# A change to a kernel

A Trainium2 kernel in raw Bass. Each change is traced through the code before it is run; then its result is given, and at the end why.

## The inputs

From the reference program:

~~~python
D_MODEL = 1024
BATCH = 1
SEQ = 256
DEPTH = 2
CHUNK = 64
Q_BLOCK = 128
HEAD_DIM = 64
RMS_EPS = 1e-6
A_HEADS = 4
A_V_DIM = 2 * HEAD_DIM
B_HEADS = 8
IDX_HEADS = 4
IDX_DIM = HEAD_DIM
TOPK_MAX = 256
C_HEADS = D_MODEL // HEAD_DIM
C_LEFT_CHUNKS = 8
C_BAND = (C_LEFT_CHUNKS + 1) * CHUNK
C_REL_CLIP = 128
T5_BUCKETS = 32
T5_MAX_DIST = 1024
T5_HEADS = A_HEADS + B_HEADS
N_GROUPS = 4
EXPERTS_PER_GROUP = 8
N_EXPERTS = N_GROUPS * EXPERTS_PER_GROUP
EXPERT_TOPK = 2
D_EXPERT = D_MODEL // 2
N_EVEN = (DEPTH + 1) // 2
N_ODD = DEPTH // 2
AB_WIDTHS = (A_HEADS * 2 * HEAD_DIM, A_HEADS * 2 * HEAD_DIM, A_HEADS * A_V_DIM,
             B_HEADS * HEAD_DIM, HEAD_DIM, HEAD_DIM, IDX_HEADS * IDX_DIM, IDX_DIM, IDX_HEADS)
AB_SPLITS = tuple(sum(AB_WIDTHS[:i + 1]) for i in range(len(AB_WIDTHS) - 1))
AB_IN = sum(AB_WIDTHS)
AB_OUT = A_HEADS * A_V_DIM + B_HEADS * HEAD_DIM
NEG = -1e30
kernel_name = "hybrid_chunk_causal_diff_dsa_band_hmoe"
def setup_inputs(seed: int = 0) -> dict:
    key = jax.random.key(seed)
    ks = jax.random.split(key, 20)
    f32 = jnp.float32
    def nrm(k, shape, fan_in):
        return jax.random.normal(k, shape, f32) * (fan_in ** -0.5)
    def gain(k, shape):
        return 1.0 + 0.02 * jax.random.normal(k, shape, f32)
    return {
        "x": jax.random.normal(ks[0], (BATCH, SEQ, D_MODEL), f32),
        "t5_bias": 0.2 * jax.random.normal(ks[1], (T5_BUCKETS, T5_HEADS), f32),
        "ln_mix": gain(ks[2], (DEPTH, D_MODEL)),
        "ln_ffn": gain(ks[3], (DEPTH, D_MODEL)),
        "ln_final": gain(ks[4], (D_MODEL,)),
        "ab_w_in": nrm(ks[5], (N_EVEN, D_MODEL, AB_IN), D_MODEL),
        "ab_w_out": nrm(ks[6], (N_EVEN, AB_OUT, D_MODEL), AB_OUT),
        "diff_lambda": 0.1 * jax.random.normal(ks[7], (N_EVEN, 4, HEAD_DIM), f32),
        "diff_subln": gain(ks[8], (N_EVEN, A_V_DIM)),
        "c_w_in": nrm(ks[9], (N_ODD, D_MODEL, 3 * C_HEADS * HEAD_DIM), D_MODEL),
        "c_w_out": nrm(ks[10], (N_ODD, C_HEADS * HEAD_DIM, D_MODEL), C_HEADS * HEAD_DIM),
        "c_rel_bias": 0.2 * jax.random.normal(ks[11], (N_ODD, 2 * C_REL_CLIP + 1, C_HEADS), f32),
        "moe_w_rg": nrm(ks[12], (DEPTH, D_MODEL, N_GROUPS), D_MODEL),
        "moe_b_rg": 0.01 * jax.random.normal(ks[13], (DEPTH, N_GROUPS), f32),
        "moe_w_re": nrm(ks[14], (DEPTH, D_MODEL, N_EXPERTS), D_MODEL),
        "moe_b_re": 0.01 * jax.random.normal(ks[15], (DEPTH, N_EXPERTS), f32),
        "moe_w_gate": nrm(ks[16], (DEPTH, N_EXPERTS, D_MODEL, D_EXPERT), D_MODEL),
        "moe_w_up": nrm(ks[17], (DEPTH, N_EXPERTS, D_MODEL, D_EXPERT), D_MODEL),
        "moe_w_down": nrm(ks[18], (DEPTH, N_EXPERTS, D_EXPERT, D_MODEL), D_EXPERT),
    }
def setup_inputs(seed=0):
    import zlib
    import numpy as np
    out = dict(_drawn_inputs(seed))
    spreads = {}
    factors = {'ln_final': 2.867, 'moe_b_rg': 7.136, 'moe_b_re': 2.922}
    for name, (base, spread) in spreads.items():
        noise = np.random.default_rng([zlib.crc32(name.encode()), seed]).standard_normal(out[name].shape)
        drawn = base * np.exp(spread * noise) if base else spread * noise
        out[name] = __import__('jax').numpy.asarray(drawn.astype(out[name].dtype))
    for name, factor in factors.items():
        out[name] = (out[name] * factor).astype(out[name].dtype)
    return out
~~~

## The kernel

This version passes the check below. Parts that the changes do not touch are left out, as marked.

~~~python
from contextlib import ExitStack
import numpy as np
import concourse.bass as bass
from concourse import mybir
FP32 = mybir.dt.float32
INT32 = mybir.dt.int32
ALU = mybir.AluOpType
ACT = mybir.ActivationFunctionType
AX = mybir.AxisListType
P = 128
SEQ, D, DEPTH = 256, 1024, 2
NT = SEQ // P
NK = D // P
# ... lines 14 to 19 left out
BUCKETS = 32
# ... lines 21 to 25 left out
F = D // 2
NF = F // P
# ... lines 28 to 34 left out
SLOT_W = NK * CW
OUT_CHUNKS = D * NK // SLOT_W
KPC = NK // OUT_CHUNKS
AT_ONCE = 2
SLOTS = P // AT_ONCE
PAIRS = EXPERTS // AT_ONCE
MAX_PASSES = SEQ // SLOTS
# ... lines 42 to 44 left out
UP_CHUNKS = 4
KPU = NK // UP_CHUNKS
CHUNKS = 2 * UP_CHUNKS + NF
BL = SEQ + P - 1
BW = BL + 1
PICKS = NT * AT_ONCE
# ... lines 51 to 53 left out
PLACES = CHUNKS + OUT_CHUNKS
# ... lines 55 to 57 left out
ROUND = PLACES // (PLACES - CHUNKS)
KEPT = ROUND - 1
def once(i, c):
    return c - OUT_CHUNKS if i == KEPT and 0 <= c - OUT_CHUNKS < ONCE else None
def place_of(i, c):
    return (i * CHUNKS + c - (ONCE if (i, c) >= (KEPT, OUT_CHUNKS) else 0)) % PLACES
# ... lines 64 to 66 left out
def loads(layer, i, c):
    p = signal_of(i, c)
    mixer = p < IN_CHUNKS[layer] or p >= CHUNKS
    return mixer + sum(once(*n) is None and signal_of(*n) == p and (n[0] < 2 or place_of(*n) == p) for n in
                       [divmod(m, CHUNKS) for m in range(i * CHUNKS + c + 1)])
def left_at(p):
    return 2 * ROUND * CHUNKS - 1 - max(m for m in range(2 * ROUND * CHUNKS) if place_of(*divmod(m, CHUNKS)) == p)
def used_before(i, c):
    p = place_of(i, c)
    return 1 + max(m for m in range(i * CHUNKS + c) if once(*divmod(m, CHUNKS)) is None and place_of(*divmod(m, CHUNKS)) == p)
# ... lines 77 to 88 left out
def events(layer):
    out, step = [], 0
    for pos, c in enumerate(ORDER[layer]):
        for quarter in range(4):
# ... lines 93 to 95 left out
            if layer == 0:
                if (c, quarter) == SPREAD_AFTER:
                    out.append(("spread", None, None))
                if (c, quarter) in INDEX_AFTER:
                    out.append(("index", INDEX_AFTER[c, quarter], None))
            if (c, quarter) in STEP_AFTER[layer]:
                out.append(("step", step, None))
                step += 1
    return out + [("step", n, None) for n in range(step, UNITS + FLUSH)]
OUT_ORDER = ([4, 5, 6, 7, 0, 1, 2, 3], [0, 1, 2, 3, 4, 5, 6, 7])
EARLY = 4
OUT_BANK = (6, 7, 4, 5)
GATHER_BANK = ((0, 1, 2, 3), (6, 7, 4, 5))
PER_BANK = 2
AREA = SLOTS * (AT_ONCE + 1)
# ... lines 111 to 116 stand in the diff
def by_dve(layer, pos):
    return ORDER[layer][pos] in BY_DVE[layer]
def copies(layer, pos):
    return sum(by_dve(layer, n) == by_dve(layer, pos) for n in range(pos + 1))
def build(nc, x, x_turned, gain0, t5, ln_mix, ln_ffn, ln_final, ab_in, ab_out, lam, subln, c_in, c_out, rel,
          w_rg, b_rg, w_re, b_re, w_gate, w_up, w_down, consts, hot_t5, hot_rel, out):
    ctx = ExitStack()
    with ctx:
        def sb(name, shape, dt=FP32):
            return ctx.enter_context(nc.sbuf_tensor(name, shape, dt))
        def sem(name):
            return ctx.enter_context(nc.semaphore(name))
        def per_layer(name):
            return [sem(f"{name}{l}") for l in range(DEPTH)]
# ... lines 131 to 138 left out
        br_gain = sb("br_gain", [P, DEPTH * ROUTES + DEPTH * NK])
        br = br_gain[:, 0:DEPTH * ROUTES].rearrange("p (l n) -> p l n", l=DEPTH)
# ... lines 141 to 143 left out
        PS = ctx.enter_context(nc.psum_tensor("PS", [P, 8, 512], FP32))
        bounce = nc.dram_tensor("bounce", [DEPTH, C_HEADS, BW], FP32, kind="Internal")
        wo = places[:, CHUNKS:PLACES, :].rearrange("p c (k n) -> p c k n", n=D)
# ... lines 147 to 152 left out
        ident = kon[:, 0:P]
        before = kon[:, P:2 * P]
# ... lines 155 to 182 left out
        pickw = at(3584, NT, AT_ONCE * SLOTS)
        pickT = at(3840, NT, P)
# ... lines 185 to 187 left out
        hid = at(4608, F)
        hidT = gain_att[:, SLOT_W:SLOT_W + F].rearrange("p (a b) -> p a b", a=NF)
# ... lines 190 to 193 left out
        late, both, early = (at(5066 + 2 * j, NT) for j in range(3))
        rd_g, re_g, rd_e, re_e = (rsm[:, o:o + NT * n].rearrange("p (t n) -> p t n", t=NT)
                                  for o, n in ((0, GROUPS), (8, GROUPS), (16, PER_GROUP), (32, PER_GROUP)))
        now, now_w = (drop0[:, o:o + NT * AT_ONCE].rearrange("p (t n) -> p t n", t=NT) for o in (0, 4))
        now_slots = drop0[:, 8:8 + SLOTS]
# ... lines 199 to 209 left out
        half = sm[:, 4:12]
# ... lines 211 to 218 left out
        gain_col = br_gain[:, DEPTH * ROUTES:DEPTH * ROUTES + DEPTH * NK]
# ... lines 220 to 233 left out
        def slot(i, c, e):
            w = SLOT_W // AT_ONCE
            return at((5120, 1536)[e], w) if once(i, c) == 0 else whole(i, c)[:, e * w:(e + 1) * w]
        s_x, s_kon, s_half = [sem(f"x_in{t}") for t in range(NT)], sem("consts_in"), sem("half_set")
        s_tab, s_lamin = sem("tables_in"), sem("lambda_in")
        s_vec, s_vecsb, s_vecout, s_z = sem("bias_rows"), sem("bias_rows_sb"), sem("bias_rows_out"), per_layer("bias_raw_in")
        s_xt, s_gcol, s_half0 = [sem(f"xt_in{j}") for j in range(2)], sem("gain_column_in"), sem("first_block_half")
        s_xud, s_xua, s_xs = sem("x_gained_dve"), sem("x_gained_act"), sem("x_scaled")
        s_dg, s_rb, s_rbs = sem("rstd_diagonal"), sem("rstd_rows"), sem("rstd_rows_sb")
        s_known = sem("counts_copied")
        s_hturn, s_hgain = sem("h_turned"), sem("h_gained")
        s_gain, s_ss, s_ms, s_rs, s_xn = sem("gain_in"), sem("squares"), sem("mean_sq"), sem("rstd"), sem("normed")
        s_turn, s_td, s_ta = sem("turned"), sem("turned_dve"), sem("turned_act")
        s_place = [[sem(f"loaded{l}_{p}") for p in range(PLACES)] for l in range(DEPTH)]
        s_once = [sem(f"once_{n}") for n in range(ONCE)]
        s_proj, s_pa, s_pd = per_layer("projected"), per_layer("proj_act"), per_layer("proj_dve")
        s_is, s_ir, s_drop = sem("index_scores"), sem("index_relu"), sem("selection")
        s_sc, s_sr, s_lo, s_ex, s_co = sem("scored"), sem("scores_read"), sem("logits"), sem("exped"), sem("combined")
        s_tp, s_pt, s_pv, s_out = sem("p_turned"), sem("pT_ready"), sem("pv_done"), per_layer("out_read")
        s_vb, s_spread, s_twice = sem("values_b_ready"), sem("spread"), sem("keys_twice")
        s_ssa, s_msa, s_rsa = sem("a_squares"), sem("a_mean_sq"), sem("a_rstd")
        s_lexp, s_lred = sem("lambda_exp"), sem("lambda_sums")
        s_sub, s_od = sem("sub_normed"), per_layer("out_projected")
        s_h = sem("residual")
        s_wr, s_br = per_layer("router_in"), sem("router_bias_in")
        s_lg, s_rd, s_re, s_ch, s_rk = (sem("route_logits"), sem("route_diff"), sem("route_exp"), sem("chosen"), sem("ranked"))
        s_go = per_layer("routed")
        s_used = per_layer("chunks_used")
        s_now, s_pk, s_pw = per_layer("columns_copied"), sem("picked"), per_layer("pick_weighted")
        s_wt, s_base = sem("weights_known"), sem("bases_known")
        s_g, s_xa, s_xd = sem("gathered"), sem("gathered_act"), sem("gathered_dve")
        s_xg, s_pkt, s_pkT = per_layer("xg_ready"), per_layer("pick_turned"), per_layer("pickT_ready")
        s_si, s_hi = per_layer("silu_ready"), per_layer("hidden_ready")
# ... lines 267 to 272 stand in the diff
            return bass.AP(bounce, l * C_HEADS * BW, [[1, P], [BW, heads], [1, SEQ]])
        block = ctx.enter_context(nc.Block())
        def proj_dst(l, c):
            if l == 0:
                return [qkA[:, 0:2], qkA[:, 2:4], qkA[:, 4:6], qkA[:, 6:8], vA[:, :, 0:CW], vA[:, :, CW:2 * CW],
                        qB[:, 0:2], qB[:, 2:4], kqi[:, 0:2], kqi[:, 2:4]][c]
            return qkC[:, 2 * c:2 * c + 2] if c < 8 else vC[:, :, (c - 8) * CW:(c - 7) * CW]
        @block.sync
        def _(sp):
            def first_loads():
                rows = place(0).rearrange("p (k n) -> p k n", n=CW)
                for half in range(2):
                    ks = slice(half * NK // 2, (half + 1) * NK // 2)
                    sp.dma_start(x_raw[:, ks], x_turned[:, ks]).then_inc(s_xt[half], 16)
                    sp.dma_start(rows[:, ks], in_v[0][ORDER[0][0], :, ks]).then_inc(s_half0 if half else s_place[0][0], 16)
# ... lines 288 to 301 left out
            def router_in(l):
                if l == 0:
                    for k in range(DEPTH):
# ... lines 305 to 308 left out
            def w_out(l, c):
                sp.dma_start(wo[:, c], out_v[l][c]).then_inc(s_place[l][CHUNKS + c], 16)
            def block_of(c):
                if c < 2 * UP_CHUNKS:
                    return (w_gate, c) if c < UP_CHUNKS else (w_up, c - UP_CHUNKS)
                return w_down, c - 2 * UP_CHUNKS
            def chunk(l, pair, i, c):
# ... lines 316 to 318 left out
                if n == 0:
                    w = SLOT_W // AT_ONCE
                    for e in range(AT_ONCE):
                        sp.dma_start(slot(i, c, e), src[l, pair, j // 2, :, j % 2, e * w:(e + 1) * w]).then_inc(signal, 16)
# ... lines 323 to 329 left out
            for l in range(DEPTH):
# ... lines 331 to 338 left out
                for c in range(0 if l else 4, IN_CHUNKS[l]):
                    if l:
                        sp.wait_ge(s_used[0], trips * CHUNKS - left_at(c))
# ... lines 342 to 345 left out
                for c in range(OUT_CHUNKS):
                    if l:
                        sp.wait_ge(s_used[0], trips * CHUNKS - left_at(CHUNKS + c))
                    w_out(l, c)
                for c in range(CHUNKS):
# ... lines 351 to 367 left out
                for c in range(OUT_CHUNKS, CHUNKS):
                    sp.wait_ge(s_used[l], used_before(1, c))
                    chunk(l, 1, 1, c)
                for i in range(2, 2 * ROUND):
                    for c in range(0, CHUNKS, 2):
                        if once(i, c) is None:
                            sp.wait_ge(s_used[l], used_before(i, c + 1))
                            two_chunks(l, i, i, c)
                sp.wait_ge(s_go[l], 1)
                trips = sp.snap(sp.value_load(more_passes[0:1, 0:1], min_val=0, max_val=MAX_PASSES - 1) * PAIRS + PAIRS)
                with sp.Fori(0, trips // ROUND - 2) as g:
                    for i in range(2 * ROUND, 3 * ROUND):
                        for c in range(0, CHUNKS, 2):
                            sp.wait_ge(s_used[l], g * (ROUND * CHUNKS) + used_before(i, c + 1))
                            two_chunks(l, (g * ROUND + i) % PAIRS, i, c)
            for q in range(2 * NT):
                t, cols = q // 2, slice(q % 2 * D // 2, (q % 2 + 1) * D // 2)
                sp.wait_ge(s_xn, DEPTH * 3 + q + 1)
# ... lines 386 to 388 left out
        def _(pool):
            pool.memset(half, -0.5).then_inc(s_half, 1)
            def rstd_of(n, t):
# ... lines 392 to 394 left out
                pool.tensor_tensor(rstd[:, t:t + 1], rstd[:, t:t + 1], half[:, 0:1], ALU.pow).then_inc(s_rs, 1)
            def carry_waits(site):
                pool.tensor_tensor(spare[:, site:site + 1], half[:, 0:1], half[:, 0:1], ALU.mult)
# ... lines 398 to 400 left out
            for l in range(DEPTH):
                if l == 0:
                    for n in range(4):
                        cols = slice(2 * n, 2 * n + 2)
# ... lines 405 to 407 left out
                        pool.tensor_tensor(rsa[:, cols], rsa[:, cols], half[:, 0:2], ALU.pow).then_inc(s_rsa, 1)
# ... lines 409 to 415 left out
                def pick_rows(i, first=False):
                    experts = bass.ds(i % PAIRS * AT_ONCE, AT_ONCE)
                    if not first:
                        pool.wait_ge(s_pw[l], i * PICKS)
                    pool.tensor_copy(now, rank[:, :, experts]).then_inc(s_now[l], 1)
                    pool.tensor_copy(now_w, comb[:, :, experts]).then_inc(s_now[l], 1)
                    pool.tensor_copy(now_slots, kon[:, bass.ds(i // PAIRS * SLOTS + 3 * P, SLOTS)]).then_inc(s_now[l], 1)
                    pool.wait_ge(s_now[l], i * 3 + 3)
                    if not first:
                        pool.wait_ge(s_pkt[l], i)
                    carry_waits(1)
                    for t in range(NT):
                        for e in range(AT_ONCE):
                            pool.tensor_scalar(pickw[:, t, e * SLOTS:(e + 1) * SLOTS], now_slots, now[:, t, e:e + 1],
                                               now_w[:, t, e:e + 1], ALU.is_equal, ALU.mult).then_inc(s_pw[l], 1)
                pool.wait_ge(s_known, NT * l + 1)
                pool.tensor_copy(tables[0:1, 0, 0:EXPERTS], known[0:1, 0, EXPERTS:2 * EXPERTS]).then_inc(s_base, 1)
                pool.tensor_scalar(tables[0:1, 1, 0:EXPERTS], known[0:1, 0, 0:EXPERTS], float(SLOTS), None, ALU.min).then_inc(s_base, 1)
# ... lines 434 to 443 left out
                if l + 1 < DEPTH:
                    for t in range(NT):
                        rstd_of(2 * l + 2, t)
            for t in range(NT):
                rstd_of(2 * DEPTH, t)
        @block.scalar
        def _(act):
# ... lines 451 to 457 left out
            def turn_copy(j, t):
                act.wait_ge(s_turn, 4 * j + 2 * t + 2)
                act.activation(xT[:, 4:8, t * P:(t + 1) * P], PS[:, 2 * t + 1].rearrange("p (k n) -> p k n", k=4), ACT.Copy)\
# ... lines 461 to 467 left out
            def probs_copy(l, u):
# ... lines 469 to 473 left out
                act.activation(pT[:, u % 2, 0:w], PS[:, 2 + u % 2, 0:w], ACT.Copy).then_inc(s_pt, 1)
            def outputs(l, u):
                kind, i, qt, _ = unit_of(l, u)
                act.wait_ge(s_pv, UNITS * l + u + 1)
                act.activation((qB if kind == "b" else qkC)[:, i, qt * P:(qt + 1) * P], PS[:, 4 + u % 2, 0:P], ACT.Copy)\
                    .then_inc(s_out[l], 1)
            def outputs_a(u):
# ... lines 481 to 486 left out
                act.activation(xn[:, qt, CW * (g - 2):CW * (g - 1)], PS[:, 4 + qt, 0:CW], ACT.Copy).then_inc(s_ssa, 1)
            def spread_copy():
                act.wait_ge(s_spread, 1)
                act.activation(vB, PS[:, 5, 0:NT * HD].rearrange("p (t n) -> p t n", t=NT), ACT.Copy).then_inc(s_vb, 1)
                act.activation(wI, PS[:, 5, NT * HD:NT * (HD + IDX_HEADS)].rearrange("p (t n) -> p t n", t=NT), ACT.Copy,
# ... lines 492 to 500 left out
            def mixer(l):
                for what, n, _ in events(l):
                    if what == "copy" and l and n == 0:
                        act.wait_ge(s_proj[l], 1)
                        for t in range(NT):
                            act.wait_ge(s_rs, 2 * 2 * l + t + 1)
                            ins = act.activation(vC[:, t, 0:CW], PS[:, 6, t * CW:(t + 1) * CW], ACT.Copy, scale=rstd[:, t:t + 1])
                        ins.then_inc(s_pa[l], 1)
                    elif what == "copy" and not by_dve(l, n):
                        act.wait_ge(s_proj[l], n + 1)
                        act.activation(proj_dst(l, ORDER[l][n]), PS[:, 6 + n % 2].rearrange("p (a n) -> p a n", a=2), ACT.Copy)\
# ... lines 512 to 514 left out
                    elif what == "index":
# ... lines 516 to 529 left out
            for k in range(1, NK, 2):
                act.wait_ge(s_xt[k // (NK // 2)], 16)
                act.activation(x_gained[:, k], x_raw[:, k], ACT.Copy, scale=gain_col[:, k:k + 1]).then_inc(s_xua, 1)
# ... lines 533 to 540 left out
            act.activation(rstd_rows, PS[:, 0, 0:SEQ], ACT.Copy).then_inc(s_rbs, 1)
            act.wait_ge(s_vec, 2)
            act.activation(rows_rel, PS[0:C_HEADS, 5, 0:BW], ACT.Copy).then_inc(s_vecsb, 1)
            act.wait_ge(s_lred, 2)
            act.activation(lsum[:, 2:4], lsum[:, 0:2], ACT.Exp).then_inc(s_lexp, 1)
            for l in range(DEPTH):
# ... lines 547 to 549 left out
                if l == 0:
                    for t in range(NT):
                        act.wait_ge(s_turn, 2 * t + 2)
                        act.activation(xT[:, 2:4, t * P:(t + 1) * P], PS[:, 2 * t + 1, 0:2 * P].rearrange("p (k n) -> p k n", k=2),
                                       ACT.Copy).then_inc(s_ta, 1)
                def counts_copy(t):
                    act.wait_ge(s_rk, 2 * NT * l + 2 * t + 2)
                    act.activation(known[:, t], PS[:, 5, t * P:t * P + 2 * EXPERTS + 1], ACT.Copy).then_inc(s_known, 1)
                def exps_of(t):
                    for j, (a, b) in enumerate(((rd_g, re_g), (rd_e, re_e))):
                        act.wait_ge(s_rd, 2 * NT * l + 2 * t + j + 1)
                        act.activation(b[:, t], a[:, t], ACT.Exp).then_inc(s_re, 1)
                for t in range(NT):
# ... lines 563 to 568 left out
                    act.activation(logT[0:ROUTES, t], PS[0:ROUTES, 6 + t, 0:P], ACT.Copy).then_inc(s_lc, 1)
                    if t == 0:
                        exps_of(0)
                def gathered_copy(b):
                    act.wait_ge(s_g, NK * l + b + 1)
                    act.activation(sorted_x[0][:, b * 512:(b + 1) * 512], PS[:, GATHER_BANK[0][b]], ACT.Copy).then_inc(s_xa, 1)
                def entry_of(i, e, j):
                    return act.value_load(tables[0:1, j, bass.ds(i * AT_ONCE + e, 1)], min_val=0, max_val=(SEQ, SLOTS, SEQ)[j])
                def entries_of(i, e):
                    return [entry_of(i, e, j) for j in range(3)]
                def ranges(entries, ready, blocks=slice(0, NK), first_of_all=False):
                    for e in range(AT_ONCE):
                        first, to, second = entries[e]
                        for t, start, at_col in ((0, first, e * SLOTS), (1, second, to + e * SLOTS)):
                            src = acts[:, bass.ds(start + (NT * D if t == 0 else 0), NK * SEQ)].rearrange("p (b n) -> p b n", b=NK)
                            dst = mix[:, bass.ds(at_col, NK * AREA)].rearrange("p (b n) -> p b n", b=NK)
                            if not (first_of_all and e == t == 0):
                                act.wait_ge(s_xg[l], ready + 2 * e + t)
                            act.activation(dst[:, blocks, 0:SLOTS], src[:, blocks, 0:SLOTS], ACT.Copy).then_inc(s_xg[l], 1)
                def experts(i, first=False, final=False):
                    if not final:
                        entries = [entries_of(i + 1, e) for e in range(AT_ONCE)]
                    act.wait_ge(s_used[l], i * CHUNKS + UP_CHUNKS)
                    if not first:
                        act.wait_ge(s_ht[l], i)
                    act.activation(hid, PS[:, 2], ACT.Silu).then_inc(s_si[l], 1)
# ... lines 595 to 603 stand in the diff
                counts_copy(1)
                act.wait_ge(s_base, 3 * l + 2)
                early = [[0 if (j, e) == (0, 0) else entry_of(0, e, j) for j in range(2)] for e in range(AT_ONCE)]
                act.wait_ge(s_base, 3 * l + 3)
                entries = [early[0] + [0], early[1] + [entry_of(0, 1, 2)]]
                exps_of(1)
                for b in range(NK // PER_BANK):
                    act.wait_ge(s_xd, NK // PER_BANK * l + b + 1)
                    if b == 0:
                        act.wait_ge(s_xa, NK // PER_BANK * (l + 1))
                    ranges(entries, b * COPIES, slice(b * PER_BANK, (b + 1) * PER_BANK), b == 0)
                act.wait_ge(s_go[l], 1)
                experts(0, first=True)
                for n in range(1, ROUND):
                    experts(n)
                if l + 1 == DEPTH:
                    act.wait_ge(s_used[l], KEPT * CHUNKS + OUT_CHUNKS + ONCE)
                    load_gain(DEPTH)
                act.wait_ge(s_go[l], 1)
                more = act.value_load(more_passes[0:1, 0:1], min_val=0, max_val=MAX_PASSES - 1)
                trips = act.snap(more * PAIRS + PAIRS)
                with act.Fori(0, trips - (ROUND + LAST)) as i:
                    experts(i + ROUND)
# ... lines 627 to 633 stand in the diff
            chain = [0]
            def link(ins):
                chain[0] += 1
                ins.then_inc(s_dve, 1)
                dve.wait_ge(s_dve, chain[0])
            def scaled(n, t, cols=slice(0, D)):
                dve.wait_ge(s_rs, 2 * n + t + 1)
                dve.wait_ge(s_gain, 16 * (DEPTH + 1))
                dve.scalar_tensor_tensor(xn[:, t, cols], h[:, t, cols], rstd[:, t:t + 1], gain[:, cols], ALU.mult, ALU.mult)\
# ... lines 643 to 708 left out
            def mixer(l):
                for what, n, _ in events(l):
# ... lines 711 to 728 left out
                    elif what == "index" and n % 2 == 1:
# ... lines 730 to 742 left out
            def gained(l, t, b):
# ... lines 744 to 746 left out
                cols = slice(512 * b, 512 * b + 512)
# ... lines 748 to 818 left out
            def later_entries():
                for j in range(1, MAX_PASSES):
                    cols = slice(j * EXPERTS, (j + 1) * EXPERTS)
                    part = prod[0:1, 1]
                    dve.tensor_scalar(tables[0:1, 0, cols], known[0:1, 0, EXPERTS:2 * EXPERTS], float(SLOTS * j), float(SEQ),
                                      ALU.add, ALU.min)
                    link(dve.tensor_scalar(part, known[0:1, 0, 0:EXPERTS], -float(SLOTS * j), 0.0, ALU.add, ALU.max))
                    link(dve.tensor_scalar(tables[0:1, 1, cols], part, float(SLOTS), None, ALU.min))
                    link(dve.tensor_scalar(part, known[0:1, 0, 0:EXPERTS], -1.0, float(SLOTS * j), ALU.mult, ALU.add))
                    link(dve.scalar_tensor_tensor(part, part, 0.0, known[0:1, 1, EXPERTS:2 * EXPERTS], ALU.max, ALU.add))
                    link(dve.tensor_scalar(tables[0:1, 2, cols], part, float(SEQ), None, ALU.min))
            def ranks(l):
# ... lines 831 to 842 left out
                for j in range(1, MAX_PASSES):
                    link(dve.tensor_scalar(stp[:, j:j + 1], mxc, float(SLOTS * j), None, ALU.is_gt))
# ... lines 845 to 855 left out
            for t in range(NT):
                dve.wait_ge(s_rs, t + 1)
                dve.tensor_scalar(rstd_diag[:, t], ident, rstd[:, t:t + 1], None, ALU.mult).then_inc(s_dg, 1)
            def scale_x():
                dve.wait_ge(s_xua, NK // 2)
                for half in range(2):
                    ks = slice(half * NK // 2, (half + 1) * NK // 2)
                    dve.tensor_tensor(xT[:, ks], x_gained[:, ks], rstd_rows.unsqueeze(1).broadcast_to((P, NK // 2, SEQ)), ALU.mult)\
# ... lines 864 to 875 left out
            for l in range(DEPTH):
                if l:
                    for t in range(NT):
                        dve.wait_ge(s_rs, 2 * 2 * l + t + 1)
                        dve.tensor_scalar(rstd_diag1[:, t], ident, rstd[:, t:t + 1], None, ALU.mult).then_inc(s_dg, 1)
                    dve.wait_ge(s_hgain, 4)
                    dve.wait_ge(s_rb, l + 1)
                    for half in range(2):
                        ks = slice(half * NK // 2, (half + 1) * NK // 2)
                        dve.tensor_tensor(xT[:, ks], x_raw[:, ks], PS[:, Y_BANK[2], 0:SEQ].unsqueeze(1).broadcast_to((P, NK // 2, SEQ)),
# ... lines 886 to 900 left out
                link(dve.memset(chose_before[:, :, EXPERTS:EXPERTS + 1], 0.0))
                route(l, 0)
                turn_copy(l + 1, 1)
                residual(l, 3)
                gained(l, 1, 1)
                picks(l, 0)
                rescaled(l, 1)
                route(l, 1)
                picks(l, 1)
# ... lines 910 to 919 stand in the diff
                    dve.tensor_copy(ye[:, 512:1024], PS[:, 7]).then_inc(s_yd[l], 1)
                experts(0)
                experts(1)
                dve.wait_ge(s_go[l], 1)
                more = dve.value_load(more_passes[0:1, 0:1], min_val=0, max_val=MAX_PASSES - 1)
                trips = dve.snap(more * PAIRS + PAIRS)
# ... lines 926 to 935 stand in the diff
                    dve.wait_ge(s_hturn, q + 1)
# ... lines 937 to 944 stand in the diff
                if l + 1 < DEPTH:
                    for q in range(1, 4):
                        gained_turn(q)
                dve.wait_ge(s_add[l], 4)
            for t in range(NT):
                for b in range(2):
                    scaled(2 * DEPTH, t, slice(512 * b, 512 * b + 512))
        @block.tensor
        def _(pe):
            mm = nc.tensor.matmul
            turns = [0]
            def half_turn(t, b):
                for kk in range(4):
                    last = nc.tensor.transpose(PS[:, 2 * t + b, kk * P:(kk + 1) * P], xn[:, t, (4 * b + kk) * P:(4 * b + kk + 1) * P], ident)
# ... lines 959 to 966 left out
            def copied(l, c):
                pos = ORDER[l].index(c)
                pe.wait_ge((s_pd if by_dve(l, pos) else s_pa)[l], copies(l, pos))
            def project_tile(l, pos, quarter):
                half, ks = quarter // 2, range(quarter % 2 * NK // 2, (quarter % 2 + 1) * NK // 2)
# ... lines 972 to 986 left out
                if c not in (4, 5) if l == 0 else c < 8:
                    m = min(P, IN_WIDTH[l] - c * CW - half * P)
                    for k in ks:
                        last = mm(bank[0:m, half * SEQ:(half + 1) * SEQ], w[:, k, half * P:half * P + m], src[:, k, :],
                                  start=(k == 0), stop=(k == NK - 1))
                else:
                    for k in ks:
                        last = mm(bank[:, half * CW:(half + 1) * CW], src[:, k, half * P:half * P + P], w[:, k, :],
# ... lines 995 to 997 left out
            def pair_scores(q, kt, qt, n, signal):
                for j in range(2):
                    last = mm(PS[:, j, 0:n], q[HD * j:HD * j + HD, qt * P:(qt + 1) * P],
                              kt[HD * j:HD * j + HD, 0:n], start=True, stop=True)
                last.then_inc(signal, 1)
            def rstd_along(l):
                pe.wait_ge(s_kon, 16)
                for t in range(NT):
                    pe.wait_ge(s_dg, NT * l + t + 1)
                    last = mm(PS[:, Y_BANK[2] if l else 0, t * P:(t + 1) * P], ones, (rstd_diag1 if l else rstd_diag)[:, t], start=True, stop=True)
# ... lines 1008 to 1014 stand in the diff
            def bias_rows():
                pe.wait_ge(s_tab, 16 * 4)
                mm(PS[0:A_HEADS + B_HEADS, 4, 0:BW], tab5, hot5, start=True, stop=True).then_inc(s_vec, 1)
                for a in range(2):
                    last = mm(PS[0:C_HEADS, 5, 0:BW], tabr[:, a], hotr[:, a], start=(a == 0), stop=(a == 1))
                last.then_inc(s_vec, 1)
            def spread():
                copied(0, 8)
                copied(0, 9)
                pe.wait_ge(s_vecsb, 2)
                for t in range(NT):
                    for n, o, src in ((HD, t * HD, kqi[HD:P, 0]), (IDX_HEADS, NT * HD + t * IDX_HEADS, kqi[HD:HD + IDX_HEADS, 3])):
                        last = nc.tensor.transpose(PS[:, 5, o:o + n], src[:, t * P:(t + 1) * P], ident[HD:HD + n, HD:HD + n])
                last.then_inc(s_spread, 1)
                for j in range(2):
                    last = mm(PS[HD:P, 4, j * SEQ:(j + 1) * SEQ], ident[0:HD, 0:HD], kqi[0:HD, 3 * j], start=True, stop=True)
# ... lines 1031 to 1055 left out
            def turn_probs(l, u):
# ... lines 1057 to 1060 left out
                for j in range(1 if kind == "a" else 2):
                    for kt in range(n // P):
                        o = (j * (n // P) + kt) * P
                        last = nc.tensor.transpose(PS[:, 2 + u % 2, o:o + P], att[:, u % ATT, j, kt * P:(kt + 1) * P], ident)
                last.then_inc(s_tp, 1)
            def values(l, u):
# ... lines 1067 to 1076 left out
                if kind == "a":
                    copied(0, 4 + i // 2)
                    for kt in range(n // P):
                        last = mm(PS[:, 4 + qt, i % 2 * A_V:(i % 2 + 1) * A_V], pT[:, u % 2, kt * P:(kt + 1) * P],
                                  vA[:, kt, i * A_V:(i + 1) * A_V], start=(kt == 0), stop=(kt == n // P - 1))
                else:
# ... lines 1083 to 1086 left out
                    for kt in range(n // P):
                        for j in range(2):
                            hd, o = 2 * i + j, (j * (n // P) + kt) * P
                            last = mm(PS[j * HD:(j + 1) * HD, 4 + u % 2, 0:P],
# ... lines 1091 to 1093 left out
            def out_part(l, q, part, signal=False):
                t, b = q // 2, q % 2
                for m in part:
                    k = m if q == 3 else OUT_ORDER[l][m]
                    if q == 0:
                        pe.wait_ge(s_place[l][CHUNKS + k // KPC], 16)
# ... lines 1100 to 1103 left out
                    last = mm(PS[:, OUT_BANK[q]], src[:, t * P:(t + 1) * P], wo[:, k // KPC, k % KPC, 512 * b:512 * b + 512],
# ... lines 1105 to 1116 left out
            def turn_heads(t):
                for b in range(2):
                    for kk in range(2):
                        k = 2 * b + kk
                        last = nc.tensor.transpose(PS[:, 2 * t + b, kk * P:(kk + 1) * P], xn[:, t, k * P:(k + 1) * P], ident)
                    last.then_inc(s_turn, 1)
                turns[0] += 1
            def mixer(l):
                for what, n, quarter in events(l):
                    if what == "tile":
# ... lines 1127 to 1129 left out
                        if l and n == 0 and quarter < 2:
                            turn_h(2 + quarter)
# ... lines 1132 to 1135 left out
                    elif what == "index":
# ... lines 1137 to 1148 left out
            def route(l, t, ks=range(NK)):
                if t == 0:
                    pe.wait_ge(s_wr[l], 32)
                for k in ks:
# ... lines 1153 to 1156 left out
                    last = mm(PS[0:ROUTES, 6 + t, 0:P], wr[:, k, :], xT[:, k, t * P:(t + 1) * P], start=(k == 0), stop=(k == NK - 1))
                if NK - 1 in ks:
                    last.then_inc(s_lT, 1)
            def route_back(l, t):
                pe.wait_ge(s_lc, NT * l + t + 1)
                nc.tensor.transpose(PS[:, 6 + t, P:P + ROUTES], logT[0:ROUTES, t], ident[0:ROUTES, 0:ROUTES]).then_inc(s_lg, 1)
            def ranks(l, t):
                pe.wait_ge(s_ch, NT * l + t + 1)
                o = t * P
                mm(PS[:, 4, o:o + EXPERTS], before, chose_before[:, t, 0:EXPERTS], start=True, stop=False)
                mm(PS[:, 4, o:o + EXPERTS], ones, chose_before[:, t, EXPERTS:2 * EXPERTS], start=False, stop=True).then_inc(s_rk, 1)
                mm(PS[:, 5, o:o + 2 * EXPERTS + 1], ones, chose_before[:, t], start=True, stop=True).then_inc(s_rk, 1)
            def gather(l, t):
                pe.wait_ge(s_pk, NT * l + t + 1)
                for b, bank in enumerate(GATHER_BANK[t]):
                    if bank == 5:
                        pe.wait_ge(s_known, NT * (l + 1))
                    for kk in range(PER_BANK):
                        k = b * PER_BANK + kk
                        last = mm(PS[:, bank, kk * SEQ:(kk + 1) * SEQ], xn[:, t, k * P:(k + 1) * P], pick[:, t], start=True, stop=True)
                    last.then_inc(s_g, 1)
            def experts(l):
                def chunk_there(n, c, rounds):
                    if once(n, c) is not None:
                        pe.wait_ge(s_once[once(n, c)], (AT_ONCE if once(n, c) == 0 else 1) * 16 * (l + 1))
                    else:
                        pe.wait_ge(s_place[l][signal_of(n, c)], rounds * (16 * (ROUND * CHUNKS // PLACES)) + 16 * loads(l, n, c))
                def up_chunk(i, first, n, rounds, c):
                    part = c // UP_CHUNKS
                    if first and c == 0:
                        pe.wait_ge(s_xa, NK // PER_BANK * (l + 1))
                    if first and c < UP_CHUNKS:
                        pe.wait_ge(s_xg[l], (c + 1) * COPIES)
                    if not first and c == 0:
                        pe.wait_ge(s_xg[l], i * COPIES + FIRST_COPIES)
                    if not first and c == UP_CHUNKS:
                        pe.wait_ge(s_pkT[l], i)
                    chunk_there(n, c, rounds)
                    w = [slot(n, c, e).rearrange("p (k n) -> p k n", k=KPU) for e in range(AT_ONCE)]
                    for kk in range(KPU):
                        k = c % UP_CHUNKS * KPU + kk
                        for e in range(AT_ONCE):
                            last = mm(PS[e * SLOTS:(e + 1) * SLOTS, 2 + part, :], xg[:, k, e * SLOTS:(e + 1) * SLOTS],
                                      w[e][:, kk, :], start=(k == 0), stop=(k == NK - 1))
                    last.then_inc(s_used[l], 1)
                def down_chunk(n, rounds, k):
                    chunk_there(n, 2 * UP_CHUNKS + k, rounds)
                    w = [slot(n, 2 * UP_CHUNKS + k, e) for e in range(AT_ONCE)]
                    for b in range(2):
                        for e in range(AT_ONCE):
                            last = mm(PS[e * SLOTS:(e + 1) * SLOTS, 6 + b, :], hidT[:, k, e * SLOTS:(e + 1) * SLOTS],
                                      w[e][:, 512 * b:512 * b + 512], start=(k == 0), stop=(k == NF - 1))
                    last.then_inc(s_used[l], 1)
                def scatter(q, first=False, final=False):
                    t, b = q // 2, q % 2
                    last = mm(PS[:, Y_BANK[q]], pickT[:, t], ye[:, 512 * b:512 * b + 512], start=first, stop=final)
                    if final:
                        last.then_inc(s_sca[l], 1)
                def ye_there(i):
# ... lines 1216 to 1221 stand in the diff
                    if not first:
                        ye_there(i - 1)
                        scatter(0, second)
                        scatter(1, second)
                    pe.wait_ge(s_hi[l], i + 1)
                    for k in range(NF):
                        last = nc.tensor.transpose(PS[:, 2, k * P:(k + 1) * P], hid[:, k * P:(k + 1) * P], ident)
                    last.then_inc(s_ht[l], 1)
                    if not first:
                        scatter(2, second)
                        scatter(3, second)
                    pe.wait_ge(s_pw[l], i * PICKS + PICKS)
                    for t in range(NT):
                        last = nc.tensor.transpose(PS[:, 3, t * P:(t + 1) * P], pickw[:, t], ident)
                    last.then_inc(s_pkt[l], 1)
                    pe.wait_ge(s_hT[l], i + 1)
                    for k in range(NF):
                        down_chunk(n, rounds, k)
                pair(0, 0, first=True)
                pair(1, 1, second=True)
                for n in range(2, ROUND):
                    pair(n, n)
                pe.wait_ge(s_go[l], 1)
                more = pe.value_load(more_passes[0:1, 0:1], min_val=0, max_val=MAX_PASSES - 1)
                rounds = pe.snap(more * (PAIRS // ROUND) + (PAIRS // ROUND - 2))
# ... lines 1247 to 1259 stand in the diff
                if l == 0:
                    pe.wait_ge(s_sub, 3)
                    turn_heads(0)
                    turned()
                else:
                    pe.wait_ge(s_out[l], UNITS - 2)
                out_part(l, 0, late)
                if l == 0:
                    pe.wait_ge(s_sub, 4)
# ... lines 1269 to 1295 left out
                experts(l)
_INS = ["x", "x_turned", "gain_column", "t5_bias", "ln_mix", "ln_ffn", "ln_final", "ab_w_in", "ab_w_out", "diff_lambda", "diff_subln", "c_w_in",
        "c_w_out", "c_rel_bias", "moe_w_rg", "moe_b_rg", "moe_w_re", "moe_b_re", "moe_w_gate", "moe_w_up", "moe_w_down"]
def shape_constants():
# ... lines 1300 to 1307 left out
    half, exact, far = BUCKETS // 2, BUCKETS // 4, 1024
    n = np.abs(dist)
    nf = np.maximum(n, 1).astype(np.float32)
    large = exact + (np.log(nf / np.float32(exact)) / np.float32(math.log(far / exact)) * np.float32(half - exact)).astype(np.int32)
    bucket = np.where(dist > 0, half, 0) + np.where(n < exact, n, np.minimum(large, half - 1))
# ... lines 1313 to 1316 left out
def tiled(inputs):
# ... lines 1318 to 1324 left out
    def up(w):
        return w.reshape(DEPTH, PAIRS, AT_ONCE, UP_CHUNKS // 2, 2, KPU, P, F).transpose(0, 1, 3, 6, 4, 2, 5, 7) \
            .reshape(DEPTH, PAIRS, UP_CHUNKS // 2, P, 2, SLOT_W)
    def down(w):
        return w.reshape(DEPTH, PAIRS, AT_ONCE, NF // 2, 2, P, D).transpose(0, 1, 3, 5, 4, 2, 6).reshape(DEPTH, PAIRS, NF // 2, P, 2, SLOT_W)
    return {"x_turned": inputs["x"][0].T.reshape(NK, P, SEQ).transpose(1, 0, 2), "gain_column": inputs["ln_mix"].reshape(DEPTH * NK, P).T,
# ... lines 1331 to 1349 left out
~~~

## The check

Each version is built for the chip and then run in the instruction-level simulator with its race detector on. The run must end, and the outputs must be finite and agree with the reference within bounds. A version can fail by a data race, a semaphore race, a deadlock, NaN or inf, wrong values, a read of memory that it has not written, or a refusal by the build. The simulator fills memory that was never written with NaN and refuses most reads of bytes that still belong to an earlier tile. The race detector takes semaphore waits and drains, with what follows from them, as order. Queue order serves between TensorE's matmuls and transposes, except in the row-tile case below; on another engine it does not order a compute instruction's write after an earlier compute instruction's read, whatever the distance. It also counts as data races, when nothing orders them, two engines on one PSUM bank and 32-partition quadrant, reads included; two matmuls from different row tiles of one tiling mode into one bank and quadrant; and two Pool instructions in which different Q7 cores both read or both write the same 16 partitions, the cores being counted from each operand's start partition. A wait on an engine's compute instruction covers its earlier compute instructions. Most reads of SBUF or PSUM bytes last written under another tensor's name are refused, padding included.

## Change 1, to the kernel above

~~~diff
--- before.py
+++ after.py
@@ -111,6 +111,7 @@
 COPIES = AT_ONCE * NT
 FIRST_COPIES = NK // PER_BANK * COPIES
 Y_BANK = (0, 1, 4, 5)
+LAST_ADDED = (0, 2, 1, 3)
 H_BANK = (2, 3, Y_BANK[0], Y_BANK[1])
 def output_due(n):
     return n >= FLUSH and (n - FLUSH) % 2 == 1
@@ -267,6 +268,7 @@
         s_ht, s_hT = per_layer("hid_turned"), per_layer("hidT_ready")
         s_ya, s_yd = per_layer("ye_act"), per_layer("ye_dve")
         s_sca, s_add = per_layer("scattered"), per_layer("added")
+        s_left = sem("left_down")
         s_lT, s_lc = sem("route_products"), sem("route_copied")
         s_dve, s_final = sem("dve_chain"), sem("final_out")
         def raw_rows(l, heads):
@@ -595,9 +597,17 @@
                     if not final:
                         act.wait_ge(s_used[l], i * CHUNKS + 2 * UP_CHUNKS)
                         ranges(entries, i * COPIES + FIRST_COPIES)
-                    act.wait_ge(s_ht[l], i + 1)
-                    act.activation(hidT, PS[:, 2].rearrange("p (k n) -> p k n", k=NF), ACT.Copy).then_inc(s_hT[l], 1)
-                    act.wait_ge(s_used[l], i * CHUNKS + CHUNKS)
+                    for half in range(2 if final else 0):
+                        ks = slice(half * NF // 2, (half + 1) * NF // 2)
+                        act.wait_ge(s_ht[l], i + 1 + half)
+                        act.activation(hidT[:, ks], PS[:, 2, half * F // 2:(half + 1) * F // 2].rearrange("p (k n) -> p k n", k=NF // 2),
+                                       ACT.Copy).then_inc(s_hT[l], 1)
+                    if final:
+                        act.wait_ge(s_left, l + 1)
+                    else:
+                        act.wait_ge(s_ht[l], i + 1)
+                        act.activation(hidT, PS[:, 2].rearrange("p (k n) -> p k n", k=NF), ACT.Copy).then_inc(s_hT[l], 1)
+                        act.wait_ge(s_used[l], i * CHUNKS + CHUNKS)
                     act.activation(ye[:, 0:512], PS[:, 6], ACT.Copy).then_inc(s_ya[l], 1)
                 for b in range(NK // PER_BANK):
                     gathered_copy(b)
@@ -627,7 +637,7 @@
                 for n in range(LAST, 0, -1):
                     experts(trips - n, final=(n == 1))
                 for t in range(NT):
-                    act.wait_ge(s_add[l], 2 * (t + 1))
+                    act.wait_ge(s_add[l], 3 + t)
                     squares(2 * l + 2, t, junk[t])
         @block.vector
         def _(dve):
@@ -910,10 +920,15 @@
                 for b in range(NK // PER_BANK):
                     gathered_copy(l, b)
                 ranks(l)
-                def experts(i):
+                def experts(i, final=False):
                     dve.wait_ge(s_used[l], i * CHUNKS + 2 * UP_CHUNKS)
                     dve.wait_ge(s_si[l], i + 1)
-                    dve.tensor_tensor(hid, PS[:, 3], hid, ALU.mult).then_inc(s_hi[l], 1)
+                    if final:
+                        for half in range(2):
+                            fs = slice(half * F // 2, (half + 1) * F // 2)
+                            dve.tensor_tensor(hid[:, fs], PS[:, 3, fs], hid[:, fs], ALU.mult).then_inc(s_hi[l], 1)
+                    else:
+                        dve.tensor_tensor(hid, PS[:, 3], hid, ALU.mult).then_inc(s_hi[l], 1)
                     dve.wait_ge(s_pkt[l], i + 1)
                     dve.tensor_copy(pickT, PS[:, 3, 0:NT * P].rearrange("p (t n) -> p t n", t=NT)).then_inc(s_pkT[l], 1)
                     dve.wait_ge(s_used[l], i * CHUNKS + CHUNKS)
@@ -926,10 +941,11 @@
                 with dve.Fori(0, trips - (PEELED + LAST)) as i:
                     experts(i + PEELED)
                 for n in range(LAST, 0, -1):
-                    experts(trips - n)
-                def summed(q):
+                    experts(trips - n, n == 1)
+                def summed(n):
+                    q = LAST_ADDED[n]
                     t, cols = q // 2, slice(512 * (q % 2), 512 * (q % 2) + 512)
-                    dve.wait_ge(s_sca[l], q + 1)
+                    dve.wait_ge(s_sca[l], n + 1)
                     dve.tensor_tensor(h[:, t, cols], PS[:, Y_BANK[q]], h[:, t, cols], ALU.add).then_inc(s_add[l], 1)
                 def gained_turn(q):
                     t, b = q // 2, q % 2
@@ -937,8 +953,8 @@
                     dve.tensor_tensor(x_raw[:, 4 * b:4 * b + 4, t * P:(t + 1) * P], PS[:, H_BANK[q]].rearrange("p (k n) -> p k n", k=4),
                                       gain_col[:, NK + 4 * b:NK + 4 * b + 4].unsqueeze(2).broadcast_to((P, 4, P)), ALU.mult)\
                         .then_inc(s_hgain, 1)
-                for q in range(3):
-                    summed(q)
+                for n in range(3):
+                    summed(n)
                 if l + 1 < DEPTH:
                     gained_turn(0)
                 summed(3)
@@ -1008,7 +1024,7 @@
                 last.then_inc(s_rb, 1)
             def turn_h(q):
                 t, b = q // 2, q % 2
-                pe.wait_ge(s_add[0], q + 1)
+                pe.wait_ge(s_add[0], LAST_ADDED.index(q) + 1)
                 for kk in range(4):
                     last = nc.tensor.transpose(PS[:, H_BANK[q], kk * P:(kk + 1) * P], h[:, t, (4 * b + kk) * P:(4 * b + kk + 1) * P], ident)
                 last.then_inc(s_hturn, 1)
@@ -1216,6 +1232,36 @@
                     pe.wait_ge(s_ya[l], i + 1)
                     pe.wait_ge(s_yd[l], i + 1)
                     pe.wait_ge(s_pkT[l], i + 1)
+                def last_pair(i, n, rounds):
+                    for c in range(2 * UP_CHUNKS):
+                        up_chunk(i, False, n, rounds, c)
+                        if c == 1:
+                            ye_there(i - 1)
+                        if c % 2:
+                            scatter(c // 2)
+                    for half in range(2):
+                        pe.wait_ge(s_hi[l], i + 1 + half)
+                        for k in range(half * NF // 2, (half + 1) * NF // 2):
+                            last = nc.tensor.transpose(PS[:, 2, k * P:(k + 1) * P], hid[:, k * P:(k + 1) * P], ident)
+                        last.then_inc(s_ht[l], 1)
+                    pe.wait_ge(s_pw[l], i * PICKS + PICKS)
+                    for t in range(NT):
+                        last = nc.tensor.transpose(PS[:, 3, t * P:(t + 1) * P], pickw[:, t], ident)
+                    last.then_inc(s_pkt[l], 1)
+                    pe.wait_ge(s_hT[l], i + 1)
+                    down_chunk(n, rounds, 0)
+                    down_chunk(n, rounds, 1)
+                    pe.wait_ge(s_hT[l], i + 2)
+                    for b in range(2):
+                        for k in range(NF // 2, NF):
+                            if b == 0:
+                                chunk_there(n, 2 * UP_CHUNKS + k, rounds)
+                            for e in range(AT_ONCE):
+                                last = mm(PS[e * SLOTS:(e + 1) * SLOTS, 6 + b, :], hidT[:, k, e * SLOTS:(e + 1) * SLOTS],
+                                          slot(n, 2 * UP_CHUNKS + k, e)[:, 512 * b:512 * b + 512], start=False, stop=(k == NF - 1))
+                        if b == 0:
+                            last.then_inc(s_left, 1)
+                    last.then_inc(s_used[l], NF // 2)
                 def pair(i, n, rounds=0, first=False, second=False):
                     for c in range(2 * UP_CHUNKS):
                         up_chunk(i, first, n, rounds, c)
@@ -1247,13 +1293,18 @@
                 with pe.Fori(0, rounds) as g:
                     for n in range(ROUND, 2 * ROUND):
                         pair(g * ROUND + n, n, g)
-                for n in range(ROUND, 2 * ROUND):
+                for n in range(ROUND, 2 * ROUND - 1):
                     pair(rounds * ROUND + n, n, rounds)
-                ye_there(rounds * ROUND + 2 * ROUND - 1)
-                for q in range(4):
+                i = rounds * ROUND + 2 * ROUND - 1
+                last_pair(i, 2 * ROUND - 1, rounds)
+                pe.wait_ge(s_ya[l], i + 1)
+                pe.wait_ge(s_pkT[l], i + 1)
+                for n, q in enumerate(LAST_ADDED):
+                    if n == 2:
+                        pe.wait_ge(s_yd[l], i + 1)
                     scatter(q, final=True)
-                    if l + 1 < DEPTH and q >= 2:
-                        turn_h(q - 2)
+                    if l + 1 < DEPTH and n >= 2:
+                        turn_h(n - 2)
             for l in range(DEPTH):
                 mixer(l)
                 late = range(EARLY, NK)
~~~

### Trace

Step 1, hunks in order.
- `LAST_ADDED = (0, 2, 1, 3)` is a new order for the final scatters and the adds.
- `s_left` is one new semaphore shared by both layers.
- ACT `experts`, final only: two half copies from bank 2 into `hidT`, each incrementing `s_hT`; the `ye` copy of bank 6 waits on `s_left`.
- ACT `squares` waits `s_add[l]` at `3 + t` instead of `2 * (t + 1)`.
- DVE `experts`, final only: `hid` is multiplied in two halves from bank 3, with two `s_hi` increments. `summed(n)` maps n through `LAST_ADDED`.
- PE `turn_h` waits on `LAST_ADDED.index(q) + 1`.
- PE `last_pair` is new: scatters between up chunks, half transposes into bank 2, and a down projection whose second half runs b-major with `s_left` after b=0.
- The PE tail peels the last pair, scatters in the new order, and calls `turn_h(n - 2)`.

Step 2, `LAST_ADDED`. Scatter n goes to q = 0, 2, 1, 3, in banks 0, 4, 1, 5. `summed(n)` waits `s_sca[l]` at n + 1 and reads the same q, so it sees its own scatter. `squares` for t=0 needs q 0 and 1; q=1 is the third add, and the wait is 3. For t=1 the wait is 4, which covers everything.

Step 3, can `turn_h` deadlock? In the tail at n=2, PE issues scatter(1), then `turn_h(0)`, which waits `s_add[0]` >= 1: `summed(0)`, which needs only `s_sca` 1. At n=3 comes scatter(3), then `turn_h(1)`, waiting `index(1)+1 = 3`: `summed(2)`, which needs `s_sca` 3, already issued. DVE then runs `gained_turn(0)`, which waits `s_hturn` 1, and afterwards `summed(3)`. No cycle appears. In layer 1's mixer `turn_h(2)` waits 2, so q=0 has been added and bank 0 read, and h for q=2 is written. `turn_h(3)` waits 4. Both are covered.

Step 4, counts in the final pair. Let i be the last index. Up chunks give `s_used` 8 increments, two `down_chunk` calls give 2, and `last.then_inc(s_used[l], NF // 2)` gives 2, since F=512 and NF=4. The total is 12 = CHUNKS, so DVE's `s_used[l] >= i * CHUNKS + CHUNKS` is met only at the end. `s_left` rises by one per layer, and ACT waits `l + 1`. `s_hi`, `s_ht` and `s_hT` each end one higher than before, and they are per layer, so nothing carries over. An increment of 2 on a compute instruction is new in the print; the Trainium skill says compute semaphores go by 1, though it does not describe a refusal of 2.

Step 5, the interleaved scatters. c=1 calls `ye_there(i - 1)` and then `scatter(0)`; c=3, 5 and 7 scatter q = 1, 2, 3. They read `pickT` and `ye` of pair i-1. DVE overwrites `pickT` only after `s_pkt[l] >= i + 1`, which PE raises after all four. ACT overwrites `ye` after `s_left`, later still. Banks 0, 1, 4 and 5 are apart from 2, 3, 6 and 7. This closes.

Step 6, the down projection in halves. k=0 and 1 write banks 6 and 7 for both b, with `start=(k == 0)`. Then b=0 finishes k=2 and 3 into bank 6 and raises `s_left`. ACT reads bank 6 while PE goes on into bank 7, a different bank. `chunk_there` for k=2 and 3 is waited at b=0 and still holds at b=1. The tail's `s_ya` covers `ye[:, 0:512]` for q=0 and 2, and `s_yd` is waited before q=1.

Step 7, `hid` halves in SBUF. DVE writes `hid[:, 0:256]` and raises `s_hi` to i+1. PE then transposes k=0 and 1, reading columns 0 to 255, while DVE writes columns 256 to 511. The bytes are disjoint, and SBUF has no bank rule in the check. DVE reads bank 3 then, which PE rewrites with the `pickw` transposes only after `s_hi` reaches i+2. No conflict there.

Step 8, bank 2 in halves. Is ACT's first half copy ordered against PE's second half transposes? PE:
`pe.wait_ge(s_hi[l], i + 1 + half)`
`nc.tensor.transpose(PS[:, 2, k * P:(k + 1) * P], ...)`
`last.then_inc(s_ht[l], 1)`.
For half 0, k=0 and 1 write `PS[:, 2, 0:256]` and `s_ht` becomes i+1. For half 1, PE waits only for `s_hi` >= i+2, which comes from DVE's second multiply, and writes `PS[:, 2, 256:512]`.
ACT: `act.wait_ge(s_ht[l], i + 1 + half)`, then reads `PS[:, 2, half * F // 2:(half + 1) * F // 2]`. For half 0 the read of columns 0 to 255 starts once `s_ht` is i+1.
A bank is 512 fp32, so both halves are one bank, on all 128 partitions and so in the same four quadrants. For these two to be ordered, either PE would wait on `s_hT` >= i+1 before k=2, or ACT would wait for `s_ht` >= i+2 before its first copy. PE's first `pe.wait_ge(s_hT[l], i + 1)` stands after the `pickw` transposes, hence after k=2 and 3. DVE's second multiply waits on nothing from ACT after `s_si`, so no indirect order exists either.

Step 9, does timing keep them apart? After `s_hi` i+1, DVE needs roughly 256 cycles and a fixed cost for its second half; PE's two transposes and ACT's copy of 256 columns run in that window. ACT begins after PE's first half and takes about 400 ns by the skill's ACTIVATE formula, while DVE's second half should end before that. Overlap is likely, and no wait forbids it in any case. The Trainium skill's PSUM page says a TensorE write and a ScalarE read of one bank and quadrant collide even at disjoint columns.

Step 10, weighing. Counts, order of adds and SBUF hazards hold. The bank 2 pair of accesses, the `hidT` first-half read against the k=2 and 3 transposes, is unordered in both layers. The check counts two engines on one bank and quadrant as a data race, and it is met in layer 0's last pair. The increment of 2 is a much weaker doubt. The forecast is a data race on PSUM bank 2.

Verdict before the run: it fails with a data race (chance of passing: 4 in 100).

### Result

The version failed with a data race.

~~~text
PsumBankConflict: PSUM bank conflict (core 0): Activation READ(PS) and the earlier PE WRITE(PS) both use PSUM bank 2, partitions 0-31, and nothing orders them: the earlier instruction is PE instruction #1285 and engine Activation is only synchronized with PE instructions through #1283.
Prior Instruction I-6384 :  PE Matmult out=[dt.float32@PS_set+1408:[[4096, 128], [1, 128]]] in=[dt.float32@acts_set+4096:[[4736, 128], [1, 128]], dt.float32@mix_set+4992:[[6144, 128], [1, 128]]] start_tensor_calc=True stop_tensor_calc=True is_transpose=True tile_size=(128, 128) tile_position=(0, 0)  update:S[hid_turned0]++1
Current Instruction I-2341 : ACT Activation wait:S[hid_turned0]>=R[Activation_tmp_2338] out=[dt.float32@gain_att_set+2048:[[2560, 128], [1, 256]]] in=[dt.float32@PS_set+1024:[[4096, 128], [1, 256]], 0, 1, 0] func=ActivationFunctionType.Copy  update:S[hidT_ready0]++1
~~~

## Trying a fix

Step 8 found it. PE #1285, at `PS` offset 1408, is the k=3 transpose in bank 2; ACT's half 0 copy reads from offset 1024 and is synchronized only through #1283, k=1. PE must wait for that copy's `s_hT` increment before transposing k=2.

~~~diff
--- before.py
+++ after.py
@@ -1242,4 +1242,6 @@
                     for half in range(2):
                         pe.wait_ge(s_hi[l], i + 1 + half)
+                        if half:
+                            pe.wait_ge(s_hT[l], i + 1)
                         for k in range(half * NF // 2, (half + 1) * NF // 2):
                             last = nc.tensor.transpose(PS[:, 2, k * P:(k + 1) * P], hid[:, k * P:(k + 1) * P], ident)
~~~

With half 1 held until `s_hT` is i + 1, ACT's half 0 read precedes k=2 and k=3, and `s_ht` at i + 2 orders half 1. No cycle arises: that copy needs only half 0's `s_ht`. Counts stay unchanged. The remaining risk is a second fault hidden behind the first, chiefly the increment of 2 on `s_used` or the reordered tail; both look sound, so passing is likely. Chance of passing: 85 in 100.

The patched version passed the check.

The run confirms that the wait closes the conflict and that no hidden fault showed, in the simulator only, as the patched version was not run on a chip. The patch cures the fault and keeps both halves. It gives up the overlap of ACT's first half copy with PE's second half transposes. "PE must wait" is too strong: step 8 also names a later ACT wait, on `s_ht` at i + 2.

## Why change 1 failed

The deciding rule is the check's bank and quadrant rule, also on the Trainium skill's PSUM page: disjoint columns still collide, with `PSUM_COLLISION` and mostly wrong reads. Before the change, all four transposes stood before the one `s_ht` increment that ACT's single copy waited for. A chip would be harmed whenever the two overlap; no run on a chip is shown.

The trace in hindsight. The forecast before the first run was right, and step 8 decided it. Step 9's estimate of overlap was not timed, and the finding does not need it. The doubt over `last.then_inc(s_used[l], NF // 2)`, an increment of 2, is settled for the build and the simulator: the patched version keeps that line. The closings of steps 3 to 7, on counts, scatters and the `hid` halves, and step 6's on the `s_left` read of bank 6, concern lines that also stand in the patched version.

To carry over. When one handoff through a PSUM bank is split into halves, check that the producer's second half waits for the consumer's first read, that this read waits for the second half, or that the two use different banks or quadrants; disjoint columns of one bank and quadrant do not separate two engines.
